# A change to a kernel

A Trainium2 kernel in raw Bass. Each change is traced through the code before it is run; then its result is given, and at the end why.

## The inputs

From the reference program:

~~~python
D_MODEL = 1024
BATCH = 1
SEQ = 512
DEPTH = 1
CHUNK = 64
HEAD_DIM = 64
D_A = 384
HEADS_A = D_A // HEAD_DIM
D_B = 256
HEADS_B = D_B // HEAD_DIM
D_C = 384
HEADS_C = D_C // HEAD_DIM
D_MIX = D_A + D_B + D_C
IN_COLS = 2 * D_A + 3 * D_B + 2 * D_C
CONV_A_WIDTH = 31
CONV_B_WIDTH = 3
SG_BLOCK = 128
PEER_HEADS = 8
D_KEY = 256
N_KEYS = 128
N_EXPERTS = N_KEYS * N_KEYS
TOPK = 16
PEER_BLOCK = 128
PLE_DIM = 256
EPS = 1e-6
DEPTH_2 = 2
N_A_LAYERS = DEPTH_2 // 2
N_B_LAYERS = DEPTH_2 - N_A_LAYERS
SSM_DIM = D_MODEL
SSM_GROUP_DIM = 16
SSM_GROUPS = SSM_DIM // SSM_GROUP_DIM
SSM_STATE = 64
SSM_CHUNK = 128
N_HEADS = 8
Q_BLOCK = 128
REL_BUCKETS = 32
REL_MAX_EXACT = REL_BUCKETS // 2
REL_MAX_DIST = 128
D_FF = 2816
CONV_WIDTH = 3
NEG_INF = -1e30
_drawn_inputs = setup_inputs
def setup_inputs(seed=0):
    out = dict(first_inputs(seed))
    for name, value in second_inputs(seed + 1).items():
        if name != "x":
            out[name + "_2"] = value
    return out
def setup_inputs(seed=0):
    import zlib
    import numpy as np
    out = dict(_drawn_inputs(seed))
    spreads = {}
    factors = {'ln_a_b': 5.007,
     'ln_c_g': 4.753,
     'ln_c_b': 8.0,
     'g_ffn': 5.452,
     'g_ple': 6.415,
     'ssm_norm_2': 5.335,
     'ssm_lambda_re_2': 64.0,
     'k_norm_2': 9.032,
     'attn_norm_2': 2.739,
     'lambda_k1_2': 4.478,
     'lambda_k2_2': 5.076,
     'ple_norm_2': 5.181,
     'subln_2': 3.206,
     'ffn_conv_b_2': 3.332}
    for name, (base, spread) in spreads.items():
        noise = np.random.default_rng([zlib.crc32(name.encode()), seed]).standard_normal(out[name].shape)
        drawn = base * np.exp(spread * noise) if base else spread * noise
        out[name] = __import__('jax').numpy.asarray(drawn.astype(out[name].dtype))
    for name, factor in factors.items():
        out[name] = (out[name] * factor).astype(out[name].dtype)
    return out
~~~

## The kernel

This version passes the check below. Parts that the changes do not touch are left out, as marked.

~~~python
import math
from contextlib import ExitStack
import numpy as np
# ... lines 4 to 9 stand in the diff
AX = mybir.AxisListType.X
P = 128
SEQ, D = 512, 1024
KT = D // P
NT = SEQ // P
EPS = 1e-6
D_A, D_B, D_C = 384, 256, 384
TA, TB, TC = D_A // P, D_B // P, D_C // P
HD = 64
HEADS_C = D_C // HD
CONV_A, CONV_B = 31, 3
HEADS, TOPK, NKEYS = 8, 16, 128
UNITS = NT * HEADS
RING = 8
GROUPS, GC, ST = 64, 16, 64
CH = 8
NCH = SEQ // CH
GT = P // GC
FF = 2816
FT = FF // P
# ... lines 30 to 32 left out
BUCKETS, MAX_DIST = 32, 128
SKEW = 3 * P
# ... lines 35 to 42 left out
    _at += _n
# ... lines 44 to 59 stand in the diff
            SLAB0[name], TILE0[name], SLABS[name], KTILES[name], TILES[name] = s, t, n, k, m
            s += n
            t += m
    def used(s):
        return s - FIRST + 1
    def full(s):
        return s // NSLOT + (1 if s % NSLOT >= FIRST % NSLOT and FIRST < NSLOT else 0)
    NORM = {}
# ... lines 68 to 70 left out
    PLES = [name for name in ("ple_a", "ple0", "ple1") if name in stages]
    ctx = ExitStack()
    with ctx:
        def sb(name, shape, dt=F32):
            return ctx.enter_context(nc.sbuf_tensor(name, shape, dt))
        def sem(name):
            return ctx.enter_context(nc.semaphore(name))
        hT = sb("hT", [P, KT, SEQ])
        aT = sb("aT", [P, KT, SEQ])
        wring = sb("wring", [P, NSLOT, WSLOT])
        cols = sb("cols", [P, NCOLS])
# ... lines 82 to 87 stand in the diff
        swap = consts[:, 3 * P:4 * P]
        ones128 = consts[:, 4 * P:5 * P]
# ... lines 90 to 93 left out
        Z = sb("Z", [P, FT * SEQ])
        R = sb("R", [P, 22528])
        banks = [ctx.enter_context(nc.psum_tensor(f"bank{i}", [P, SEQ], F32)) for i in range(8)]
        def view(arena, at, *shape):
            n = int(np.prod(shape))
            v = arena[:, at:at + n]
            if len(shape) == 2:
                v = v.rearrange("p (a b) -> p a b", b=shape[1])
            elif len(shape) == 3:
                v = v.rearrange("p (a b c) -> p a b c", b=shape[1], c=shape[2])
# ... lines 104 to 109 stand in the diff
            return ap.rearrange("p a b -> p (a b)")
        biasD = nc.dram_tensor("biasD", [P, HEADS * SKEW], F32, kind="Internal")
        uD = nc.dram_tensor("uD", [KT, P, SEQ], F32, kind="Internal")
        yD = nc.dram_tensor("yD", [KT, P, SEQ], F32, kind="Internal")
        stage_done = sem("stage_done")
        loaded = sem("loaded")
        w_full = [sem(f"w_full{i}") for i in range(NSLOT)]
        w_used = sem("w_used")
        mm_done = sem("mm_done")
        evac_done = sem("evac_done")
        sq_ready, sq_used, stat_ready = sem("sq_ready"), sem("sq_used"), sem("stat_ready")
# ... lines 121 to 128 stand in the diff
        cb = view(R, 4208, TB, SEQ)
# ... lines 130 to 136 left out
        vld, in_mm, in_ev = sem("vld"), sem("in_mm"), sem("in_ev")
# ... lines 138 to 150 left out
        s0 = 2 * RING * D + NT * D
# ... lines 152 to 172 left out
        u_full = [sem(f"u_full{i}") for i in range(RING)]
        v_full = [sem(f"v_full{i}") for i in range(RING)]
        u_used, v_used = sem("u_used"), sem("v_used")
        q_cur, sc_mm, sc_used, top_done, ex_done, dots_done, gelu_done, actg_done, diag_done, out_used, idx_ready = [
            sem(n) for n in ("q_cur", "sc_mm", "sc_used", "top_done", "ex_done", "dots_done", "gelu_done",
                             "actg_done", "diag_done", "out_used", "idx_ready")]
        nt_mm, nt_ev, back_mm, back_used = sem("nt_mm"), sem("nt_ev"), sem("back_mm"), sem("back_used")
# ... lines 180 to 187 stand in the diff
        kpow = Z[:, 8384:8384 + 2 * CH]
        jnum = Z[:, 8400:8400 + NCH]
# ... lines 190 to 208 left out
        xpad = view(R, 20736, GT, NCH + 1)
        decay = view(R, 21256, GT, NCH)
# ... lines 211 to 213 left out
        [ssm_loaded, u_stored, u_back, powers_ready, g_ready, e_ready, h_mm, h_ev, bt_mm, t_mm, bt_ev, te_ev, s_v_mm, vs_ready, vp_mm,
         yv_ready, yp_mm, x_ready, y_mm, yo_ev, y_stored, y_back, y_total, ph_ready, tab_ready, prep] = [
# ... lines 216 to 234 stand in the diff
        qh = R[:, 4096:4608]
# ... lines 236 to 246 left out
            sem(n) for n in ("kv_loaded", "a2_ready", "v2_mm", "v2_ev", "gq_ready", "gq_mm", "gq_sqrt", "gq_out",
                             "lam_ready", "lam_exp", "b_mm", "b_ev", "b_stored", "b_back", "at_sc", "rel_ready", "sc_free",
                             "mx_ready", "exp_done", "cb_done", "tr_mm", "tr_ev", "pv_mm", "o_ev", "qh_ready",
                             "vh_ready")]
        GATED = [name for name in ("ple_a", "glu", "ple0", "ple1") if name in stages]
        FFNS = [name for name in ("up0", "up1") if name in stages]
# ... lines 253 to 263 left out
            eng.wait_ge(stage_done, after(name))
# ... lines 265 to 289 stand in the diff
            if stage("w_out"):
                stream("w_out")
            if stage("w_q"):
                sp.wait_ge(stage_done, after("mixer"))
                sp.dma_start(keysT, A["keysT"]).then_inc(keys_loaded, 16)
                sp.dma_start(iota16, A["iota16"]).then_inc(keys_loaded, 16)
# ... lines 296 to 298 left out
            for name in stages:
# ... lines 300 to 326 left out
                                     flat(yD, n).rearrange("(s p j) -> p s j", p=P, j=NCH)).then_inc(y_back, 16)
# ... lines 328 to 338 stand in the diff
                    sp.wait_ge(b_stored, 16)
                    sp.dma_start(near_bias, bass.AP(biasD, P - 1, [[HEADS * SKEW - 1, P], [SKEW, HEADS], [1, 2 * P]]))\
                      .then_inc(b_back, 16)
            sp.wait_ge(stage_done, 4 * len(stages))
            sp.dma_start(A["outT"], hT[:, :, :]).then_inc(out_stored, 16)
            sp.wait_ge(out_stored, 16)
        @block.tensor
        def _(pe):
# ... lines 347 to 350 left out
                              stop=(k == KT - 1)).then_inc(sq_used, 1)
# ... lines 352 to 389 stand in the diff
                    for u in range(NBANK):
# ... lines 391 to 416 stand in the diff
                    if i:
                        pe.wait_ge(g_c, i)
# ... lines 419 to 424 stand in the diff
                        pe.wait_ge(mix_used, 1)
                    for T in range(NT):
                        for hh in range(2):
# ... lines 428 to 430 left out
                            mm = pe.matmul(out, ones_row[0:1, 0:HD], bs_row[0:1, h * P:(h + 1) * P],
                                           start=False, stop=True, tile_position=(0, hh * HD))
# ... lines 433 to 443 stand in the diff
                    for k in range(KT):
                        mm = pe.transpose(banks[6 + k // 4][:, (k % 4) * P:(k % 4 + 1) * P],
                                          aT[:, k, T * P:(T + 1) * P], ident)
                        if k % 4 == 3:
                            mm.then_inc(nt_mm, 1)
                barrier(pe, "w_q")
            if stage("peer"):
# ... lines 451 to 484 left out
                for k in range(KT):
                    if k >= 2:
                        pe.wait_ge(back_used, k - 1)
                    for T in range(NT):
                        mm = pe.transpose(banks[6 + k % 2][:, T * P:(T + 1) * P], acc[:, T, k * P:(k + 1) * P], ident)
                    mm.then_inc(back_mm, 1)
# ... lines 491 to 503 stand in the diff
                    barrier(pe, f"down{i}")
# ... lines 505 to 511 left out
            if stage("final_a"):
                norm_stats(NORM["final_a"])
# ... lines 514 to 520 stand in the diff
                    zero = isinstance(n, int) and n == 0
                    pe.wait_ge(g_ready, n + 1)
                    for half in range(2):
                        if not zero:
                            pe.wait_ge(bt_ev, n * 2 - (1 - half))
                        for g in range(4):
                            mm = pe.transpose(banks[half][:, g * P:(g + 1) * P], row(gmat[:, par, half * 4 + g, :, :]),
# ... lines 528 to 583 left out
                recur(KT - 2, 0)
# ... lines 585 to 612 stand in the diff
                        pe.wait_ge(b_ev, h - 1)
                    pe.matmul(banks[h % 2][:, 0:SKEW], relb[:, h * P:(h + 1) * P], onehot,
                              start=True, stop=True).then_inc(b_mm, 1)
                barrier(pe, "kv")
            if stage("attn"):
                def head(h, first=False):
# ... lines 619 to 628 left out
                    for qt in range(NT):
# ... lines 630 to 643 left out
                        for kt in range(qt + 1):
                            mm = pe.matmul(banks[6][:, qt * P:(qt + 1) * P], vh[:, kt, :],
                                           attT[:, qt % 2, kt, :], start=(kt == 0), stop=(kt == qt))
                        mm.then_inc(pv_mm, 1)
# ... lines 648 to 650 left out
                for h in range(HEADS):
# ... lines 652 to 658 stand in the diff
                ple("ple1")
        @block.scalar
        def _(ac):
# ... lines 662 to 668 left out
            def copies(name, out):
                t0, n = TILE0[name], TILES[name]
                with ac.Fori(0, n // NBANK) as r:
                    for u in range(NBANK):
                        ac.wait_ge(mm_done, r * NBANK + used(t0 + u))
                        ac.activation(out[:, r * NBANK + u, :], banks[u][:, :], ACT.Copy).then_inc(evac_done, 1)
# ... lines 675 to 752 left out
            def sigmoids(name, gate):
                t0 = TILE0[name]
                for n in range(KT):
                    t = t0 + 2 * n + gate
# ... lines 757 to 763 stand in the diff
                barrier(ac, name)
            def feed_forward(i):
                if stage(f"up{i}"):
                    norm_squares(NORM[f"up{i}"])
                    t0, base = TILE0[f"up{i}"], FT * FFNS.index(f"up{i}")
# ... lines 769 to 878 left out
            if stage("glu"):
                sigmoids("glu", 1)
                barrier(ac, "glu")
            feed_forward(0)
            if stage("ple0"):
                ple("ple0")
# ... lines 885 to 890 stand in the diff
                    group_square(2 * b, KQ[:, 2 * b, :])
# ... lines 892 to 926 left out
            if stage("attn_o"):
                barrier(ac, "attn_o")
            feed_forward(1)
            if stage("ple1"):
# ... lines 931 to 943 stand in the diff
                    for u in range(NBANK):
                        ve.wait_ge(mm_done, r * NBANK + used(t0 + u))
                        h = hT[:, r * NBANK + u, :]
                        ve.tensor_tensor(h, h, banks[u][:, :], ALU.add).then_inc(evac_done, 1)
            ve.memset(eps[:, :], EPS)
            ve.memset(ones_row[:, :], 1.0)
# ... lines 950 to 956 stand in the diff
                for i in range(TA):
                    ve.tensor_tensor(ypad[:, i, CONV_A - 1:], zt[:, i, :], zt[:, TA + i, :], ALU.mult)
# ... lines 959 to 1006 left out
# ... lines 1007 to 1012 stand in the diff
                ve.memset(wsT[HD:P, :, 0:HD], 0.0)
                ve.drain().then_inc(v_norm, 1)
                for pr in range(TC):
                    ve.wait_ge(mix_mm, pr + 1)
                    ve.tensor_tensor(y[:, TA + TB + pr, :], banks[6 + pr % 2][:, :], zt[:, 12 + pr, :], ALU.mult)\
# ... lines 1018 to 1023 stand in the diff
                norm_apply(NORM["w_q"], "g_ffn", aT)
                barrier(ve, "w_q")
# ... lines 1026 to 1114 left out
            def gated(name, gate):
                t0, base = TILE0[name], KT * GATED.index(name)
                for n in range(KT):
                    t = t0 + 2 * n
                    ve.wait_ge(mm_done, used(t + 1))
                    ve.wait_ge(sg_ready, base + n + 1)
                    ve.tensor_tensor(pe_in[:, n % 2, :], sg[:, n % 2, :], banks[(t + 1 - gate) % NBANK][:, :],
                                     ALU.mult).then_inc(evac_done, 2)
# ... lines 1123 to 1134 stand in the diff
                        for u in range(2):
                            for gv in range(2):
                                buf, bank = conv[:, u, gv, :], banks[(2 * u + gv) % NBANK]
                                at = (r * 4 + (2 * u + gv)) * 3 + w0
                                ve.wait_ge(c_ready, r * 4 + (2 * base + 2 * u + gv + 1))
# ... lines 1140 to 1142 left out
                                ve.scalar_tensor_tensor(buf[:, 2:], bank[:, 0:SEQ - 2], cols[:, bass.ds(at, 1)],
                                                        buf[:, 2:], ALU.mult, ALU.add).then_inc(evac_done, 1)
                                done = ve.drain()
# ... lines 1146 to 1153 stand in the diff
                    barrier(ve, f"down{i}")
            def group_scale(m, x, gain):
# ... lines 1156 to 1158 left out
                ve.scalar_tensor_tensor(x, x, gain, gi[:, m % 2, :], ALU.mult, ALU.mult).then_inc(gq_out, 1)
# ... lines 1160 to 1169 left out
                ve.drain()
# ... lines 1171 to 1182 stand in the diff
                def each(x, n):
                    return x.unsqueeze(2).broadcast_to([P, GROUPS, n])
# ... lines 1185 to 1223 left out
                mul(bigN, each(fi, GC), bb)
                ve.drain()
# ... lines 1226 to 1233 stand in the diff
                ve.drain()
                ve.tensor_copy(shifts[:, 0:P], ident)
                ve.memset(shifts[:, P:], 0.0)
                ve.drain().then_inc(powers_ready, 1)
                barrier(ve, "ssm_in")
            if stage("ssm"):
# ... lines 1240 to 1249 left out
                def recur(n, par, last=False):
# ... lines 1251 to 1266 left out
                    if not (isinstance(n, int) and n == 0):
                        ve.wait_ge(y_mm, n)
# ... lines 1269 to 1274 stand in the diff
                with ve.Fori(0, KT // 2 - 2) as i:
# ... lines 1276 to 1280 left out
                for n in range(KT):
                    ve.scalar_tensor_tensor(uperm[:, n, :], uperm[:, n, :], col("ssm_d", n), uall[:, n, :],
# ... lines 1283 to 1299 stand in the diff
                ve.drain().then_inc(rel_ready, 1)
                ve.tensor_reduce(lams[:, 0:2, 0], lamt[:, :, :], AX, ALU.add)
# ... lines 1302 to 1308 left out
            if stage("attn"):
# ... lines 1310 to 1350 left out
                for h in range(HEADS):
# ... lines 1352 to 1357 stand in the diff
            if stage("ple1"):
                ple("ple1", "ple_norm1")
        @block.gpsimd
        def _(po):
# ... lines 1362 to 1375 stand in the diff
                def gather(ring, table, arrived, used_up, n, par, i, at):
                    for k in range(TOPK):
                        slot = k % RING
                        if k % 4 == 0 and not (i is None and n == 0 and k < RING):
                            if i is not None:
                                po.wait_ge(beats, i * (2 * BEATS) + (par * BEATS + at + k // 4 + 1))
                            po.wait_ge(used_up, n * TOPK + (k - RING + 4))
# ... lines 1383 to 1400 left out
            for name in stages[1 + stages.index("peer") if "peer" in stages else 1:]:
                if name in ("mixer", "w_out", "w_q", "peer"):
                    continue
                def matrices(n, par):
                    grp = bass.ds(n * GT, GT)
                    for dst, a1, b1, a2, b2, i0, op, used_up, count, ready in (
# ... lines 1407 to 1411 left out
                        dst = dst[:, par, :, :, :]
                        po.tensor_tensor(dst, a1[:, grp, i0:i0 + CH].unsqueeze(3).broadcast_to([P, GT, CH, GC]),
                                         b1[:, grp, :].unsqueeze(2).broadcast_to([P, GT, CH, GC]), ALU.mult)
                        po.tensor_tensor(gtmp, a2[:, grp, i0:i0 + CH].unsqueeze(3).broadcast_to([P, GT, CH, GC]),
                                         b2[:, grp, :].unsqueeze(2).broadcast_to([P, GT, CH, GC]), ALU.mult)
# ... lines 1417 to 1422 stand in the diff
# ... lines 1423 to 1427 left out
                if name == "attn":
                    def head(h, first=False):
# ... lines 1430 to 1435 left out
                        if not first:
                            po.wait_ge(pv_mm, h * 4)
                            tick()
                        po.tensor_copy(vh, vt[:, :, bass.ds(h * P, P)])
                        po.drain().then_inc(vh_ready, 1)
                    head(0, True)
                    with po.Fori(0, HEADS - 1) as i:
# ... lines 1443 to 1456 stand in the diff
def _buckets():
# ... lines 1458 to 1463 left out
def _lay_out(inputs):
    f = np.float32
    g = {k: np.asarray(v) for k, v in inputs.items()}
    def slabs(w):
        k, m = w.shape
        return np.ascontiguousarray(w.reshape(k // P, P, m // P, P).transpose(2, 1, 0, 3).reshape(m // P, P, k))
    def tiles(x):
        return np.ascontiguousarray(x.reshape(x.shape[0] // P, P, -1).transpose(1, 0, 2))
    def column(v):
# ... lines 1473 to 1480 stand in the diff
    out["w_out"], out["w_q"] = slabs(g["w_out"][0]), slabs(g["w_q"][0])
# ... lines 1482 to 1491 left out
        up = slabs(g["ffn_w_up_2"][i])
# ... lines 1493 to 1501 left out
    glu = slabs(permuted(g["ssm_w_glu_2"][0], 0))
# ... lines 1503 to 1511 left out
    out["ssm_k"] = np.ascontiguousarray(np.broadcast_to(powers, (P, 2 * CH)))
# ... lines 1513 to 1519 stand in the diff
    rb = g["rel_bias_2"]
    out["relb"] = np.ascontiguousarray(np.broadcast_to(rb[:, :, None], (BUCKETS, HEADS, P)))
    onehot = np.zeros((BUCKETS + 1, SKEW), f)
# ... lines 1523 to 1527 left out
    half = np.arange(P) // HD
    consts = [np.eye(P), np.full((P, P), 1.0 / D), (half[:, None] == half[None]) / HD,
              np.roll(np.eye(P), HD, axis=0), np.full((P, P), 1.0 / P), np.where(half, 1.0, -1.0)[:, None]]
# ... lines 1531 to 1545 left out
def kernel(**inputs):
# ... lines 1547 to 1550 left out
    A = {}
    for name, shape in _ins().items():
        assert arrays[name].shape == shape, (name, arrays[name].shape, shape)
        A[name] = nc.dram_tensor(name + "_dram", shape, F32, kind="ExternalInput").ap()
    A["outT"] = nc.dram_tensor("outT_dram", (P, KT, SEQ), F32, kind="ExternalOutput").ap()
# ... lines 1556 to 1559 left out
~~~

## The check

Each version is built for the chip and then run in the instruction-level simulator with its race detector on. The run must end, and the outputs must be finite and agree with the reference within bounds. A version can fail by a data race, a semaphore race, a deadlock, NaN or inf, wrong values, a read of memory that it has not written, or a refusal by the build. The simulator fills memory that was never written with NaN and refuses most reads of bytes that still belong to an earlier tile. The race detector takes semaphore waits and drains, with what follows from them, as order. Queue order serves between TensorE's matmuls and transposes, except in the row-tile case below; on another engine it does not order a compute instruction's write after an earlier compute instruction's read, whatever the distance. It also counts as data races, when nothing orders them, two engines on one PSUM bank and 32-partition quadrant, reads included; two matmuls from different row tiles of one tiling mode into one bank and quadrant; and two Pool instructions in which different Q7 cores both read or both write the same 16 partitions, the cores being counted from each operand's start partition. A wait on an engine's compute instruction covers its earlier compute instructions. Most reads of SBUF or PSUM bytes last written under another tensor's name are refused, padding included.

## Change 1, to the kernel above

~~~diff
--- before.py
+++ after.py
@@ -4,6 +4,7 @@
 import concourse.bass as bass
 from concourse import mybir
 F32 = mybir.dt.float32
+F16, BF16 = mybir.dt.float16, mybir.dt.bfloat16
 U32 = mybir.dt.uint32
 ALU = mybir.AluOpType
 ACT = mybir.ActivationFunctionType
@@ -44,16 +45,17 @@
 NCOLS = _at
 WSLOT = 11 * P
 NSLOT = NBANK = 4
-LAYERS = [("w_in", 15, 8, 15), ("w_out", 8, 8, 8), ("w_q", 16, 8, 16), ("ple_a", 8, 10, 16), ("ssm_in", 8, 8, 8),
-          ("glu", 16, 8, 16), ("up0", 44, 8, 44), ("down0", 16, 11, 8), ("ple0", 8, 10, 16), ("w_k", 8, 8, 8),
+NSPLIT = 2
+LAYERS = [("w_in", 18, 8, 18), ("w_out", 8, 8, 8), ("w_q", 16, 8, 16), ("ple_a", 8, 10, 16), ("ssm_in", 8, 8, 8),
+          ("glu", 16, 8, 16), ("up0", 44, 8, 44), ("down0", 16, 11, 8), ("ple0", 8, 10, 16), ("w_k", 8, 8, 8), ("w_v", 8, 8, 8),
           ("attn_q", 8, 8, 8), ("attn_o", 8, 8, 8), ("up1", 44, 8, 44), ("down1", 16, 11, 8), ("ple1", 8, 10, 16)]
 STAGES = ["setup", "mixer", "w_out", "w_q", "peer", "ple_a", "final_a", "ssm_in", "ssm", "glu",
           "up0", "down0", "ple0", "kv", "attn", "attn_o", "up1", "down1", "ple1"]
-LAYER_STAGE = {"w_in": "mixer", "w_k": "kv", "attn_q": "kv"}
+LAYER_STAGE = {"w_in": "mixer", "w_k": "kv", "w_v": "kv", "attn_q": "kv"}
 def build(nc, A, first=0, last=99):
     stages = [s for i, s in enumerate(STAGES) if i == 0 or first <= i <= last]
     SLAB0, TILE0, SLABS, KTILES, TILES = {}, {}, {}, {}, {}
-    FIRST = 1 if "mixer" in stages else NSLOT
+    FIRST = 2 if "mixer" in stages else NSLOT
     s = t = FIRST
     for name, n, k, m in LAYERS:
         if LAYER_STAGE.get(name, name) in stages:
@@ -82,6 +84,7 @@
         rstd = sb("rstd", [P, 2, SEQ])
         sq = sb("sq", [P, 2, SEQ])
         consts = sb("consts", [P, 5 * P + 1])
+        xt = sb("xt", [P, 2, SEQ])
         ident = consts[:, 0:P]
         onesD = consts[:, P:2 * P]
         blk64 = consts[:, 2 * P:3 * P]
@@ -104,6 +107,13 @@
             elif len(shape) == 4:
                 v = v.rearrange("p (a b c d) -> p a b c d", b=shape[1], c=shape[2], d=shape[3])
             return v
+        def parts_of(arena, at, tiles, width):
+            v = arena[:, at:at + tiles * width].bitcast(F16)
+            return v.rearrange("p (k h n) -> p k h n", h=2, n=width)
+        def low(ap):
+            return ap.bitcast(BF16)
+        xs = parts_of(R, 14848, KT, SEQ)
+        wsp = parts_of(R, 18944, NSPLIT, WSLOT)
         def col(name, i=0, n=1):
             return cols[:, COLS[name] + i:COLS[name] + i + n]
         def row(ap):
@@ -121,8 +131,7 @@
         rs_ready, a_ready = sem("rs_ready"), sem("a_ready")
         setup_ready = sem("setup_ready")
         out_stored = sem("out_stored")
-        zt = view(Z, 0, 15, SEQ)
-        wv = view(Z, 15 * SEQ, KT, D_C)
+        zt = view(Z, 0, 18, SEQ)
         ypad = view(R, 0, TA, SEQ + CONV_A - 1)
         ca = view(R, 1632, TA, SEQ)
         mpad = view(R, 3168, TB, SEQ + CONV_B - 1)
@@ -180,8 +189,11 @@
         pT = view(R, 0, 2, SEQ)
         sg = view(R, 1024, 2, SEQ)
         pe_in = view(R, 2048, 2, SEQ)
-        p_loaded, sg_ready = sem("p_loaded"), sem("sg_ready")
-        beat, beats = sb("beat", [P, 2]), sem("beats")
+        ps = parts_of(R, 3072, 2, SEQ)
+        p_loaded, sg_ready, p_split = sem("p_loaded"), sem("sg_ready"), sem("p_split")
+        split_done, x_split = sem("split_done"), sem("x_split")
+        SPLITS = [name for name in ("w_out", "glu", "attn_o") if name in stages]
+        beat, beats = sb("beat", [P, 3]), sem("beats")
         uperm = view(Z, 0, KT, SEQ)
         uall = view(Z, KT * SEQ, KT, SEQ)
         spar = view(Z, 8192, 3, GROUPS)
@@ -216,19 +228,18 @@
             sem(n) for n in ("ssm_loaded", "u_stored", "u_back", "powers_ready", "g_ready", "e_ready", "h_mm", "h_ev", "bt_mm", "t_mm",
                              "bt_ev", "te_ev", "s_v_mm", "vs_ready", "vp_mm", "yv_ready", "yp_mm", "x_ready",
                              "y_mm", "yo_ev", "y_stored", "y_back", "y_total", "ph_ready", "tab_ready", "prep")]
-        ffz = view(Z, 0, FT, SEQ)
+        ffz = parts_of(Z, 0, FT, SEQ)
         conv = view(R, 0, 2, 2, SEQ)
         c_ready, g_conv, g_act, prod_done = [sem(n) for n in ("c_ready", "g_conv", "g_act", "prod_done")]
         KQ = view(Z, 0, 2 * HEADS, SEQ)
         vt = view(R, 0, NT, D)
-        a2 = view(R, 4096, KT, SEQ)
-        wvv = view(R, 8192, KT, D)
-        gs = view(R, 16384, 2, SEQ)
-        gi = view(R, 17408, 2, SEQ)
-        relb = R[0:BUCKETS + 1, 18432:18432 + HEADS * P]
-        onehot = R[0:BUCKETS + 1, 19456:19456 + SKEW]
-        lamv = view(R, 19840, 4, HD)
-        lams = view(R, 20096, 8, 1)
+        a2s = parts_of(R, 4096, KT, SEQ)
+        vf = view(R, 8192, KT, SEQ)
+        gs, gi = rstd, xt
+        relb = R[0:BUCKETS + 1, 12288:12288 + HEADS * P]
+        onehot = R[0:BUCKETS + 1, 13312:13312 + SKEW]
+        lamv = view(R, 13696, 4, HD)
+        lams = view(R, 13952, 8, 1)
         bias_sb = view(Z, 8192, HEADS, SKEW)
         near_bias = view(R, 20480, HEADS, 2 * P)
         nlam, sub1, lamt = sb("nlam", [P, 1]), sb("sub1", [P, 1]), sb("lamt", [P, 2, HD])
@@ -265,25 +276,26 @@
         @block.sync
         def _(sp):
             def stream(name):
-                n, s0 = SLABS[name], SLAB0[name]
+                s0, n = SLAB0[name], SLABS[name]
                 k = KTILES[name] * P
                 W = A[name]
-                if s0 % NSLOT or n % NSLOT:
-                    for s in range(s0, s0 + n):
-                        if s - NSLOT >= FIRST:
-                            sp.wait_ge(w_used, used(s - NSLOT + 1))
-                        sp.dma_start(wring[:, s % NSLOT, 0:k], W[s - s0]).then_inc(w_full[s % NSLOT], 16)
+                straight = n if s0 % NSLOT or n % NSLOT else NSLOT if s0 - NSLOT < FIRST else 0
+                for i in range(straight):
+                    s = s0 + i
+                    if s - NSLOT >= FIRST:
+                        sp.wait_ge(split_done, used(s - NSLOT))
+                    sp.dma_start(wring[:, s % NSLOT, 0:k], W[i]).then_inc(w_full[s % NSLOT], 16)
+                if straight == n:
                     return
-                with sp.Fori(0, n // NSLOT) as r:
+                with sp.Fori(0, (n - straight) // NSLOT) as r:
                     for u in range(NSLOT):
-                        sp.wait_ge(w_used, r * NSLOT + used(s0 + u - NSLOT + 1))
-                        sp.dma_start(wring[:, u, 0:k], W[r * NSLOT + u]).then_inc(w_full[u], 16)
+                        sp.wait_ge(split_done, r * NSLOT + used(s0 + straight + u - NSLOT))
+                        sp.dma_start(wring[:, u, 0:k], W[r * NSLOT + (straight + u)]).then_inc(w_full[u], 16)
             sp.dma_start(hT[:, :, :], A["xT"]).then_inc(loaded, 16)
             sp.dma_start(cols[:, :], A["cols"]).then_inc(loaded, 16)
             sp.dma_start(consts[:, :], A["consts"]).then_inc(loaded, 16)
             if stage("mixer"):
                 stream("w_in")
-                sp.dma_start(wv, A["w_v_in"]).then_inc(vld, 16)
                 sp.dma_start(wsT, A["wsT"]).then_inc(vld, 16)
                 sp.dma_start(vrows, A["vrows"]).then_inc(vld, 16)
                 sp.dma_start(bs_row, A["b_s"]).then_inc(vld, 16)
@@ -328,11 +340,11 @@
                 if name == "kv":
                     stream("w_k")
                     sp.wait_ge(stage_done, after(before))
-                    sp.dma_start(wvv, A["w_v"]).then_inc(kv_loaded, 16)
                     sp.dma_start(relb[0:BUCKETS, :].rearrange("b (h p) -> b h p", p=P), A["relb"])\
                       .then_inc(kv_loaded, 16)
                     sp.dma_start(onehot, A["onehot"]).then_inc(kv_loaded, 16)
                     sp.dma_start(lamv, A["lam"]).then_inc(kv_loaded, 16)
+                    stream("w_v")
                     stream("attn_q")
                     sp.wait_ge(b_ev, HEADS)
                     sp.dma_start(biasD.ap().rearrange("p (h m) -> p h m", m=SKEW), bias_sb).then_inc(b_stored, 16)
@@ -352,38 +364,44 @@
             def free_bank(t, r, step):
                 if step or t - NBANK >= FIRST:
                     pe.wait_ge(evac_done, r * step + used(t - NBANK))
-            def product(bank, slot, k0, n, x, norm, first_of_slab=True):
+            PARTS = ((0, 0), (0, 1), (1, 0))
+            def product(bank, slot, k0, n, x, ready=None, base=0, start=True, stop=True, first_of_slab=True):
                 for k in range(n):
-                    if norm is not None:
-                        pe.wait_ge(a_ready, KT * norm + k + 1)
-                    mm = pe.matmul(bank[:, :], wring[:, slot, (k0 + k) * P:(k0 + k + 1) * P], x[:, k, :],
-                                   start=(k == 0), stop=(k == n - 1))
-                    if k == 0 and first_of_slab:
-                        mm.then_inc(w_used, 1)
+                    if ready is not None:
+                        pe.wait_ge(ready, base + k + 1)
+                    for p, (i, j) in enumerate(PARTS):
+                        w, v = wsp[:, slot, i, (k0 + k) * P:(k0 + k + 1) * P], x[:, k, j, :]
+                        mm = pe.matmul(bank[:, :], low(w) if i else w, low(v) if j else v,
+                                       start=(start and k == 0 and p == 0), stop=(stop and k == n - 1 and p == 2))
+                        if k == 0 and p == 0 and first_of_slab:
+                            mm.then_inc(w_used, 1)
                 return mm
-            def plain(name, x, norm=None):
+            def plain(name, x, ready=None, base=0):
                 n, s0, t0, kt = SLABS[name], SLAB0[name], TILE0[name], KTILES[name]
                 if s0 % NSLOT or n % NSLOT:
                     for i in range(n):
                         s, t = s0 + i, t0 + i
-                        pe.wait_ge(w_full[s % NSLOT], 16 * full(s))
+                        pe.wait_ge(split_done, used(s))
                         free_bank(t, 0, 0)
-                        product(banks[t % NBANK], s % NSLOT, 0, kt, x, norm if i == 0 else None).then_inc(mm_done, 1)
+                        product(banks[t % NBANK], s % NSPLIT, 0, kt, x, ready if i == 0 else None, base)\
+                            .then_inc(mm_done, 1)
                     return
                 with pe.Fori(0, n // NSLOT) as r:
                     for u in range(NSLOT):
-                        pe.wait_ge(w_full[u], r * 16 + 16 * full(s0 + u))
+                        pe.wait_ge(split_done, r * NSLOT + used(s0 + u))
                         free_bank(t0 + u, r, NSLOT)
-                        product(banks[u], u, 0, kt, x, norm if u == 0 else None).then_inc(mm_done, 1)
-            def paired(name, x, norm):
+                        product(banks[u], u % NSPLIT, 0, kt, x, ready if u == 0 else None, base).then_inc(mm_done, 1)
+            def paired(name, x, ready, base):
                 n, s0, t0 = SLABS[name], SLAB0[name], TILE0[name]
                 with pe.Fori(0, n // NSLOT) as r:
                     for u in range(NSLOT):
-                        pe.wait_ge(w_full[u], r * 16 + 16 * full(s0 + u))
+                        pe.wait_ge(split_done, r * NSLOT + used(s0 + u))
                         free_bank(t0 + 2 * u, r, 2 * NSLOT)
-                        product(banks[2 * u % NBANK], u, 0, KT, x, norm if u == 0 else None).then_inc(mm_done, 1)
+                        product(banks[2 * u % NBANK], u % NSPLIT, 0, KT, x, ready if u == 0 else None, base)\
+                            .then_inc(mm_done, 1)
                         free_bank(t0 + 2 * u + 1, r, 2 * NSLOT)
-                        product(banks[(2 * u + 1) % NBANK], u, KT, 2, pT, None, False).then_inc(mm_done, 1)
+                        product(banks[(2 * u + 1) % NBANK], u % NSPLIT, KT, 2, ps, first_of_slab=False)\
+                            .then_inc(mm_done, 1)
             def halves(name, x):
                 n, s0, t0, kt = SLABS[name], SLAB0[name], TILE0[name], KTILES[name]
                 with pe.Fori(0, n // (2 * NSLOT)) as r:
@@ -391,26 +409,22 @@
                         free_bank(t0 + u, r, NBANK)
                         for half in range(2):
                             v = 2 * u + half
-                            pe.wait_ge(w_full[v % NSLOT], r * 32 + 16 * full(s0 + v))
-                            for k in range(kt):
-                                mm = pe.matmul(banks[u][:, :], wring[:, v % NSLOT, k * P:(k + 1) * P],
-                                               x[:, half * kt + k, :], start=(v % 2 == 0 and k == 0),
-                                               stop=(half == 1 and k == kt - 1))
-                                if k == 0:
-                                    mm.then_inc(w_used, 1)
+                            pe.wait_ge(split_done, r * (2 * NSLOT) + used(s0 + v))
+                            mm = product(banks[u], v % NSPLIT, 0, kt, x[:, half * kt:(half + 1) * kt, :, :],
+                                         start=(half == 0), stop=(half == 1))
                         mm.then_inc(mm_done, 1)
             pe.wait_ge(loaded, 48)
             barrier(pe, "setup")
             if stage("mixer"):
                 norm_stats(NORM["mixer"])
-                plain("w_in", aT, NORM["mixer"])
-                pe.wait_ge(vld, 64)
+                plain("w_in", xs, a_ready, KT * NORM["mixer"])
+                pe.wait_ge(evac_done, used(TILE0["w_in"] + 17))
                 for T in range(NT):
                     if T >= 2:
                         pe.wait_ge(v_ev, T - 1)
-                    for k in range(KT):
-                        mm = pe.matmul(banks[6 + T % 2][:, 0:D_C], aT[:, k, T * P:(T + 1) * P], wv[:, k, :],
-                                       start=(k == 0), stop=(k == KT - 1))
+                    for k in range(TC):
+                        mm = pe.transpose(banks[6 + T % 2][:, k * P:(k + 1) * P], zt[:, 15 + k, T * P:(T + 1) * P],
+                                          ident)
                     mm.then_inc(v_mm, 1)
                 pe.wait_ge(conv_ready, 1)
                 for i in range(TA):
@@ -419,6 +433,7 @@
                     pe.matmul(banks[4][:, :], blk64, ca[:, i, :], start=True, stop=True).then_inc(gm_mm, 1)
                     pe.wait_ge(g_sq, i + 1)
                     pe.matmul(banks[5][:, :], blk64, sq[:, i % 2, :], start=True, stop=True).then_inc(gm_mm, 1)
+                pe.wait_ge(vld, 48)
                 pe.wait_ge(v_norm, 1)
                 for pr in range(TC):
                     if pr == 2:
@@ -433,11 +448,11 @@
                     mm.then_inc(mix_mm, 1)
                 barrier(pe, "mixer")
             if stage("w_out"):
-                plain("w_out", y)
+                plain("w_out", xs, x_split, KT * SPLITS.index("w_out"))
                 barrier(pe, "w_out")
             if stage("w_q"):
                 norm_stats(NORM["w_q"])
-                plain("w_q", aT, NORM["w_q"])
+                plain("w_q", xs, a_ready, KT * NORM["w_q"])
                 for T in range(NT):
                     if T >= 1:
                         pe.wait_ge(nt_ev, 2 * T)
@@ -491,13 +506,13 @@
                 barrier(pe, "peer")
             def ple(name):
                 norm_stats(NORM[name])
-                pe.wait_ge(p_loaded, 16 * (PLES.index(name) + 1))
-                paired(name, aT, NORM[name])
+                pe.wait_ge(p_split, PLES.index(name) + 1)
+                paired(name, xs, a_ready, KT * NORM[name])
                 barrier(pe, name)
             def feed_forward(i):
                 if stage(f"up{i}"):
                     norm_stats(NORM[f"up{i}"])
-                    plain(f"up{i}", aT, NORM[f"up{i}"])
+                    plain(f"up{i}", xs, a_ready, KT * NORM[f"up{i}"])
                     barrier(pe, f"up{i}")
                 if stage(f"down{i}"):
                     halves(f"down{i}", ffz)
@@ -514,7 +529,7 @@
                 barrier(pe, "final_a")
             if stage("ssm_in"):
                 norm_stats(NORM["ssm_in"])
-                plain("ssm_in", aT, NORM["ssm_in"])
+                plain("ssm_in", xs, a_ready, KT * NORM["ssm_in"])
                 barrier(pe, "ssm_in")
             if stage("ssm"):
                 def input_matrices(n, par):
@@ -585,28 +600,28 @@
                 recur(KT - 1, 1, True)
                 barrier(pe, "ssm")
             if stage("glu"):
-                plain("glu", aT)
+                plain("glu", xs, x_split, KT * SPLITS.index("glu"))
                 barrier(pe, "glu")
             feed_forward(0)
             if stage("ple0"):
                 ple("ple0")
             if stage("kv"):
                 norm_stats(NORM["kv"])
-                plain("w_k", aT, NORM["kv"])
-                pe.wait_ge(a2_ready, KT)
-                plain("attn_q", a2)
-                pe.wait_ge(kv_loaded, 64)
+                plain("w_k", xs, a_ready, KT * NORM["kv"])
+                plain("w_v", xs)
+                plain("attn_q", a2s, a2_ready, 0)
                 for T in range(NT):
                     for c in range(2):
                         b = 2 * T + c
                         if b >= 2:
                             pe.wait_ge(v2_ev, b - 1)
-                        for k in range(KT):
-                            mm = pe.matmul(banks[6 + c][:, :], aT[:, k, T * P:(T + 1) * P],
-                                           wvv[:, k, c * SEQ:(c + 1) * SEQ], start=(k == 0), stop=(k == KT - 1))
+                        for k in range(4):
+                            mm = pe.transpose(banks[6 + c][:, k * P:(k + 1) * P], vf[:, 4 * c + k, T * P:(T + 1) * P],
+                                              ident)
                         mm.then_inc(v2_mm, 1)
                         group_stat(2 * b, blk64)
                         group_stat(2 * b + 1, blk64)
+                pe.wait_ge(kv_loaded, 48)
                 pe.wait_ge(rel_ready, 1)
                 for h in range(HEADS):
                     if h >= 2:
@@ -652,7 +667,7 @@
                     group_stat(2 * HEADS + h, ones128)
                 barrier(pe, "attn")
             if stage("attn_o"):
-                plain("attn_o", aT)
+                plain("attn_o", xs, x_split, KT * SPLITS.index("attn_o"))
                 barrier(pe, "attn_o")
             feed_forward(1)
             if stage("ple1"):
@@ -757,7 +772,8 @@
                     ac.wait_ge(mm_done, used(t))
                     if n >= 2:
                         ac.wait_ge(evac_done, used(t0 + 2 * n - 3))
-                    ac.activation(sg[:, n % 2, :], banks[t % NBANK][:, :], ACT.Sigmoid).then_inc(sg_ready, 1)
+                    ac.activation(sg[:, n % 2, :], banks[t % NBANK][:, :], ACT.Sigmoid)\
+                      .then_inc(sg_ready, 1)
             def ple(name):
                 norm_squares(NORM[name])
                 sigmoids(name, 0)
@@ -885,6 +901,7 @@
             if stage("kv"):
                 norm_squares(NORM["kv"])
                 copies("w_k", KQ[:, 0:HEADS, :])
+                copies("w_v", vf)
                 copies("attn_q", KQ[:, HEADS:, :])
                 ac.drain()
                 for b in range(2 * NT):
@@ -931,13 +948,26 @@
                 ple("ple1")
         @block.vector
         def _(ve):
-            def norm_apply(i, gains, out):
+            def split_tile(dst, src):
+                ve.drain()
+                ve.tensor_copy(dst[:, 0, :], src)
+                ve.drain()
+                return ve.tensor_tensor(low(dst[:, 1, :]), src, dst[:, 0, :], ALU.subtract)
+            def norm_scale(i):
                 ve.wait_ge(rs_ready, i + 1)
                 ve.reciprocal(rstd[:, 0, :], rstd[:, 1, :])
                 ve.drain()
+            def norm_tiles(gains, parts, ready, out=None):
                 for k in range(KT):
-                    ve.scalar_tensor_tensor(out[:, k, :], hT[:, k, :], col(gains, k), rstd[:, 0, :],
-                                            ALU.mult, ALU.mult).then_inc(a_ready, 1)
+                    t = xt[:, k % 2, :] if out is None else out[:, k, :]
+                    ve.scalar_tensor_tensor(t, hT[:, k, :], col(gains, k), rstd[:, 0, :], ALU.mult, ALU.mult)
+                    split_tile(parts[:, k, :, :], t).then_inc(ready, 1)
+            def norm_apply(i, gains, out=None):
+                norm_scale(i)
+                norm_tiles(gains, xs, a_ready, out)
+            def split_input(src):
+                for k in range(KT):
+                    split_tile(xs[:, k, :, :], src[:, k, :]).then_inc(x_split, 1)
             def residual(name):
                 t0, n = TILE0[name], TILES[name]
                 with ve.Fori(0, n // NBANK) as r:
@@ -950,7 +980,7 @@
             ve.wait_ge(loaded, 48)
             barrier(ve, "setup")
             if stage("mixer"):
-                norm_apply(NORM["mixer"], "g_mix", aT)
+                norm_apply(NORM["mixer"], "g_mix")
                 ve.memset(ypad[:, :, 0:CONV_A - 1], 0.0)
                 ve.memset(mpad[:, :, 0:CONV_B - 1], 0.0)
                 ve.wait_ge(evac_done, used(TILE0["w_in"] + 2 * TA - 1))
@@ -1007,6 +1037,7 @@
                 ve.drain()
                 ve.tensor_tensor(vg, vg, vstat[:, 0, :].unsqueeze(2).broadcast_to([P, G, HD]), ALU.mult)
                 ve.drain()
+                ve.wait_ge(vld, 48)
                 ve.tensor_tensor(vtok, vtok, vrows[:, 0, :].unsqueeze(1).broadcast_to([P, NT, D_C]), ALU.mult)
                 ve.drain()
                 ve.tensor_tensor(vtok, vtok, vrows[:, 1, :].unsqueeze(1).broadcast_to([P, NT, D_C]), ALU.add)
@@ -1018,6 +1049,7 @@
                       .then_inc(mix_used, 1)
                 barrier(ve, "mixer")
             if stage("w_out"):
+                split_input(y)
                 residual("w_out")
                 barrier(ve, "w_out")
             if stage("w_q"):
@@ -1123,12 +1155,16 @@
                     ve.drain()
                     ve.tensor_tensor(hT[:, n, :], hT[:, n, :], pe_in[:, n % 2, :], ALU.add)
             def ple(name, gains):
-                norm_apply(NORM[name], gains, aT)
+                norm_apply(NORM[name], gains)
+                ve.wait_ge(p_loaded, 16 * (PLES.index(name) + 1))
+                split_tile(ps[:, 0, :, :], pT[:, 0, :])
+                split_tile(ps[:, 1, :, :], pT[:, 1, :])
+                ve.drain().then_inc(p_split, 1)
                 gated(name, 0)
                 barrier(ve, name)
             def feed_forward(i):
                 if stage(f"up{i}"):
-                    norm_apply(NORM[f"up{i}"], f"ffn_norm{i}", aT)
+                    norm_apply(NORM[f"up{i}"], f"ffn_norm{i}")
                     base = FT * FFNS.index(f"up{i}")
                     w0 = COLS[f"ffn_w{i}"]
                     with ve.Fori(0, FT // 2) as r:
@@ -1146,8 +1182,9 @@
                                 if gv == 0:
                                     done.then_inc(g_conv, 1)
                             ve.wait_ge(g_act, r * 2 + (base + u + 1))
-                            ve.tensor_tensor(ffz[:, r * 2 + u, :], conv[:, u, 0, :], conv[:, u, 1, :],
+                            ve.tensor_tensor(xt[:, u, :], conv[:, u, 0, :], conv[:, u, 1, :],
                                              ALU.mult).then_inc(prod_done, 1)
+                            split_tile(ffz[:, r * 2 + u, :, :], xt[:, u, :])
                     barrier(ve, f"up{i}")
                 if stage(f"down{i}"):
                     residual(f"down{i}")
@@ -1171,12 +1208,15 @@
             if stage("ple_a"):
                 ple("ple_a", "g_ple")
             if stage("final_a"):
-                norm_apply(NORM["final_a"], "g_final", hT)
+                norm_scale(NORM["final_a"])
+                for k in range(KT):
+                    ve.scalar_tensor_tensor(hT[:, k, :], hT[:, k, :], col("g_final", k), rstd[:, 0, :],
+                                            ALU.mult, ALU.mult).then_inc(a_ready, 1)
                 barrier(ve, "final_a")
             def mul(out, a, b):
                 ve.tensor_tensor(out, a, b, ALU.mult)
             if stage("ssm_in"):
-                norm_apply(NORM["ssm_in"], "ssm_norm", aT)
+                norm_apply(NORM["ssm_in"], "ssm_norm")
                 dt, ld, th, fr, fi, den, nr, ab, th8, decay8, tmp = [small[:, i, :] for i in range(11)]
                 lr, li = spar[:, 0, :], spar[:, 1, :]
                 G16 = [P, GROUPS, 2 * CH]
@@ -1226,8 +1266,6 @@
                 mul(bb, each(fr, GC), bb)
                 mul(bbp, each(fr, GC), bbp)
                 ve.tensor_scalar(row(Cm), row(Cm), nsgn[:, :], None, ALU.mult)
-                ve.memset(xpad[:, :, 0:1], 0.0)
-                ve.memset(decay[:, :, 0:1], 0.0)
                 ve.drain()
                 ve.tensor_tensor(bb, bb, bigP, ALU.add)
                 ve.tensor_tensor(bbp, bbp, bigN, ALU.subtract)
@@ -1269,6 +1307,8 @@
                     ve.tensor_tensor(xpad[:, :, 1:], t1.rearrange("p (g j) -> p g j", j=NCH),
                                      t2.rearrange("p (g j) -> p g j", j=NCH), ALU.subtract)
                     ve.drain().then_inc(x_ready, 1)
+                ve.memset(xpad[:, :, 0:1], 0.0)
+                ve.memset(decay[:, :, 0:1], 0.0)
                 angles(0)
                 recur(0, 0)
                 recur(1, 1)
@@ -1283,17 +1323,16 @@
                                             ALU.mult, ALU.add).then_inc(y_total, 1)
                 barrier(ve, "ssm")
             if stage("glu"):
+                split_input(aT)
                 gated("glu", 1)
                 barrier(ve, "glu")
             feed_forward(0)
             if stage("ple0"):
                 ple("ple0", "ple_norm0")
             if stage("kv"):
-                norm_apply(NORM["kv"], "kv_norm", aT)
-                for k in range(KT):
-                    ve.scalar_tensor_tensor(a2[:, k, :], hT[:, k, :], col("attn_norm", k), rstd[:, 0, :],
-                                            ALU.mult, ALU.mult).then_inc(a2_ready, 1)
-                ve.wait_ge(kv_loaded, 64)
+                norm_apply(NORM["kv"], "kv_norm")
+                norm_tiles("attn_norm", a2s, a2_ready)
+                ve.wait_ge(kv_loaded, 48)
                 ve.memset(relb[BUCKETS:BUCKETS + 1, :], NEG)
                 ve.tensor_tensor(lamt[:, :, :], lamv[:, 0:4:2, :], lamv[:, 1:4:2, :], ALU.mult)
                 ve.tensor_scalar(sub1[:, :], col("subln"), 1.0 - LAM_INIT, None, ALU.mult)
@@ -1352,6 +1391,7 @@
                     group_scale(2 * HEADS + h, aT[:, h, :], sub1[:, :])
                 barrier(ve, "attn")
             if stage("attn_o"):
+                split_input(aT)
                 residual("attn_o")
                 barrier(ve, "attn_o")
             feed_forward(1)
@@ -1362,14 +1402,37 @@
             def tick():
                 po.tensor_tensor(beat[:, 0:1], beat[:, 1:2], beat[:, 1:2], ALU.add)
                 po.drain()
-            po.memset(beat[:, :], 0.0)
+            def split(name):
+                s0, n, w = SLAB0[name], SLABS[name], KTILES[name] * P
+                def slab(s, r=0):
+                    src, slot = wring[:, s % NSLOT, 0:w], s % NSPLIT
+                    po.wait_ge(w_full[s % NSLOT], r * 16 + 16 * full(s))
+                    if not (isinstance(r, int) and s - NSPLIT < FIRST):
+                        po.wait_ge(w_used, r * NSLOT + used(s - NSPLIT + 1))
+                    po.tensor_tensor(wsp[:, slot, 0, 0:w], src, one.broadcast_to([P, w]), ALU.mult)
+                    po.drain()
+                    po.tensor_tensor(low(wsp[:, slot, 1, 0:w]), src, wsp[:, slot, 0, 0:w], ALU.subtract)
+                    po.drain().then_inc(split_done, 1)
+                straight = n if s0 % NSLOT or n % NSLOT else NSLOT if s0 - NSPLIT < FIRST else 0
+                for i in range(straight):
+                    slab(s0 + i)
+                if straight < n:
+                    with po.Fori(0, (n - straight) // NSLOT) as r:
+                        for u in range(NSLOT):
+                            slab(s0 + straight + u, r)
+            one = beat[:, 2:3]
+            po.memset(beat[:, 0:2], 0.0)
+            po.memset(one, 1.0)
             po.drain()
             barrier(po, "setup")
             if stage("mixer"):
+                split("w_in")
                 barrier(po, "mixer")
             if stage("w_out"):
+                split("w_out")
                 barrier(po, "w_out")
             if stage("w_q"):
+                split("w_q")
                 barrier(po, "w_q")
             if stage("peer"):
                 BEATS = 2 * TOPK // 4
@@ -1417,6 +1480,11 @@
                         po.drain()
                         po.tensor_tensor(dst, dst, gtmp, op)
                         po.drain().then_inc(ready, 1)
+                if name in ("ple_a", "ssm_in", "glu", "up0", "down0", "ple0", "attn_o", "up1", "down1", "ple1"):
+                    split(name)
+                if name == "kv":
+                    for layer in ("w_k", "w_v", "attn_q"):
+                        split(layer)
                 if name == "ssm_in":
                     po.wait_ge(powers_ready, 1)
                     matrices(0, 0)
@@ -1443,14 +1511,14 @@
                         head(i + 1)
                 barrier(po, name)
 def _ins():
-    shapes = {"xT": (P, KT, SEQ), "cols": (P, NCOLS), "consts": (P, 5 * P + 1), "w_v_in": (P, KT, D_C),
+    shapes = {"xT": (P, KT, SEQ), "cols": (P, NCOLS), "consts": (P, 5 * P + 1),
               "wsT": (P, HEADS_C, P), "vrows": (P, 2, D_C), "b_s": (1, HEADS_C * P), "keysT": (P, 2 * HEADS, P),
               "iota16": (P, TOPK), "expert_u": (NKEYS * NKEYS, D), "expert_v": (NKEYS * NKEYS, D)}
     for name, n, k, _ in LAYERS:
         shapes[name] = (n, P, k * P)
     for name in ("ple_a", "ple0", "ple1"):
         shapes["p_" + name] = (P, 2, SEQ)
-    shapes.update({"w_v": (P, KT, D), "ssm_par": (P, 3, GROUPS), "ssm_bc": (P, 4, GROUPS, GC),
+    shapes.update({"ssm_par": (P, 3, GROUPS), "ssm_bc": (P, 4, GROUPS, GC),
                    "ssm_k": (P, 2 * CH), "ssm_j": (P, NCH), "lam": (P, 4, HD), "relb": (BUCKETS, HEADS, P),
                    "onehot": (BUCKETS + 1, SKEW)})
     return shapes
@@ -1473,8 +1541,7 @@
         return v.reshape(-1, P).T
     out = {"xT": tiles(g["x"][0].T)}
     w_in = g["w_in"][0]
-    out["w_in"] = slabs(w_in[:, :15 * P])
-    out["w_v_in"] = tiles(w_in[:, 15 * P:])
+    out["w_in"] = slabs(w_in)
     out["wsT"] = np.ascontiguousarray(g["w_s"][0].transpose(2, 0, 1))
     out["vrows"] = np.ascontiguousarray(np.broadcast_to(np.stack([g["ln_c_g"][0], g["ln_c_b"][0]]), (P, 2, D_C)))
     out["b_s"] = g["b_s"][0].reshape(1, -1)
@@ -1513,7 +1580,7 @@
     out["ssm_j"] = np.ascontiguousarray(np.broadcast_to(np.arange(NCH, dtype=f), (P, NCH)))
     nk = 2 * HEADS * HD
     out["w_k"] = slabs(g["kv_w_2"][:, :nk])
-    out["w_v"] = tiles(g["kv_w_2"][:, nk:])
+    out["w_v"] = slabs(g["kv_w_2"][:, nk:])
     out["attn_q"], out["attn_o"] = slabs(g["attn_w_q_2"][0]), slabs(g["attn_w_o_2"][0])
     lam = np.stack([g[f"lambda_{x}_2"][0] for x in ("q1", "k1", "q2", "k2")])
     out["lam"] = np.ascontiguousarray(np.broadcast_to(lam, (P, 4, HD)))
~~~

### Trace

1. Hunks in order.
- Adds F16/BF16 and NSPLIT=2. `w_in` becomes 18 slabs, `w_v` becomes a streamed layer, and FIRST=2.
- New `xt` [P,2,SEQ]; `xs` at R 14848; `wsp` at R 18944.
- `zt` grows to 18 tiles and `wv` goes. `ps` at R 3072; semaphores `p_split`, `split_done`, `x_split`; `beat` [P,3].
- `ffz` becomes fp16 parts. `a2s`, `vf`, `relb`, `onehot`, `lamv`, `lams` move; `gs, gi = rstd, xt`.
- `stream` waits on `split_done`. PE does three products per K tile, and its V products become transposes.
- Vector splits activations. The `xpad`/`decay` memsets move into `ssm`. Pool splits weights.
- Host layouts follow.

2. Space in R. `xs` is 8*512=4096 words, 14848..18944. `wsp` is 2*1408=2816 words, 18944..21760, below 22528. `ps` is 3072..4096, just after `pe_in` (2048..3072). In kv: `vt` 0..4096, `a2s` 4096..8192, `vf` 8192..12288, `relb` to 13312, `onehot` to 13696, `lamv` to 13952, `lams` to 13960. These are disjoint from `xs`. `zt` ends at 9216 in Z, and `ffz` is 22*512=11264 words, exactly Z.

3. SBUF total. The printed tensors take 205316 bytes per partition (hT and aT 32768, wring 22528, rstd, sq and xt 12288, consts 2564, Z 45056, R 90112). The usable space is about 212,800. That leaves about 7,500 bytes for `cols` and small tensors, some of whose lines are left out; the total cannot be formed. `xt` adds only 4096.

4. Slab counters with FIRST=2. `w_in` has s0=2, so 2%4 is nonzero and it runs straight. Slab 2: `full` = 0+1, threshold 16 on w_full[2]. Slab 4: slot 0, full 1. Slab 6: slot 2, full 2. The DMA of slab 6 waits `split_done` >= used(2)=1. The last slab, 19, waits used(15)=14. `w_out` starts at 20, a multiple of 4, and every later layer adds a multiple of 4 slabs and tiles, so the Fori slots stay static. The counts hold.

5. Does Pool overwrite a `wsp` slot still being read? Slab s waits `w_used` >= used(s-1), raised by the first matmul of slab s-1. The Trainium skill's TensorE page says matmuls start and complete in program order, so all matmuls of slab s-2, the previous user of slot s%2, have finished. In `paired` the second product has `first_of_slab=False`, so the count stays one per slab. The first slabs, 2 and 3, skip the wait. In a Fori r is not an int, so the wait stays: `w_out` r=0 u=0 waits used(19)=18, which the last `w_in` slab supplies.

6. Could the ring deadlock? PE slab s needs split s; Pool split s needs PE's start on s-1; SP's load of s needs split s-4. The chain descends. In kv, SP blocks in `stream("w_k")` before the `relb` DMAs. Vector reaches `ve.wait_ge(kv_loaded, 48)` only after both norm passes, so w_k can drain. `wsT` now follows `w_in` as before, and PE waits `vld` only after the convolution statistics.

7. Pool's own hazards: high part, `po.drain()`, low part, drain with `split_done`. `one` is memset and drained before setup ends. All operands are SBUF and 128 partitions, so each core keeps its own.

8. Vector's own hazards. `split_tile` drains before the cast and again before the subtract. `xt[:, 0, :]` is read at k=6 and rewritten at the next even trip; the drains at k=7 stand between. In the feed-forward loop, `xt[:, 1, :]` from k=7 is rewritten only after `done = ve.drain()`. Across trips the conv drains separate it again.

9. `gs = rstd` while `rstd[:, 0, :]` still serves `norm_tiles("attn_norm", ...)`? Scalar reaches group squares only after `copies("attn_q", ...)`, whose matmuls wait `a2_ready` to 8. The last of those increments follows the last read of rstd. `gi = xt` is written by Vector after `ve.drain().then_inc(rel_ready, 1)` if the omitted group calls follow it, as the printed order suggests.

10. V transposes. In the mixer PE waits used(TILE0+17) = 18 evacuations, so all of `zt[:, 15+k]` is present if Scalar evacuates 18 tiles by plain copy; those lines are left out. In kv, the last `attn_q` tile waits `evac_done` for `attn_q` tile 3, so every `w_v` tile is already in `vf`. Banks 6 and 7 keep their `v_ev`/`v2_ev` waits.

11. Waits removed with blocks: `vld` 64 becomes 48 for three DMAs; Vector, which reads `vrows` and zeroes part of `wsT`, gains its own `ve.wait_ge(vld, 48)`. `kv_loaded` is 48 for three DMAs. PE's `p_loaded` becomes `p_split`, raised on a drain after both `ps` tiles.

12. `near_bias` (20480..22528) overlaps `wsp`. Its DMA follows `b_stored`, which follows `b_ev`; those matmuls stand after `attn_q` on PE, so `wsp` reads are done. `xpad` (20736) and `decay` (21256) overlap `wsp` too, and the memsets move past the ssm_in barrier, which settles that. Drains inside `recur` come before `x_ready`; `angles` is left out.

13. `keysT` and `iota16` are loaded during w_out/w_q, when `wsp` is live. Their placement is left out; if `iota16` lay at `s0` in R (20480) it would collide. The load waits for the mixer's end, which would suit a place in Z over `zt` equally well. No printed line shows a conflict.

14. Values. High fp16 (11 bits) plus a bf16 remainder leaves about 2^-20 relative error; the dropped low*low term is about 2^-22 or less. Normalised inputs and gains sit far from fp16's top of 65504. Accumulation starts only at k=0, p=0, and `halves` starts only at half 0. The Trainium skill does not say whether fp16 and bf16 operands may meet in one matmul; it forbids nothing there.

15. Weighing. The riskiest new access is Pool's rewrite of a `wsp` slot, closed by `po.wait_ge(w_used, r * NSLOT + used(s - NSPLIT + 1))`. What remains open lies in unseen placements in R during the mixer, w_q and ssm_in, where a data race would come first. The forecast is that it passes.

Verdict before the run: it passes the check (chance of passing: 66 in 100).

### Result

The version passed the check.

## Why change 1 passed

A near version was refused by the build:

~~~text
AssertionError: tensor_tensor on nc.gpsimd: max with in0 dt.float32, in1 dt.float32 and out dt.float16 has no Pool-engine datapath: with a floating-point out the Pool engine runs only pow, or add, subtract and mult on floating-point inputs (neuron-cc: NCC_IBIR766 "the Pool engine only supports pow/add/subtract/mult for float TensorTensor", or NCC_IXCG966 / NCC_IXCG083 when in0 is a 32- or 64-bit integer); use nc.vector.tensor_tensor
  line 1400, in build: @block.gpsimd
  line 1427, in _: split("w_in")
  line 1418, in split: one(s0 + i)
  line 1412, in one: po.tensor_tensor(wsp[:, slot, 0, 0:w], src, src, ALU.max)
~~~

From that version to this one:

~~~diff
--- before.py
+++ after.py
@@ -194,5 +194,5 @@
         split_done, x_split = sem("split_done"), sem("x_split")
         SPLITS = [name for name in ("w_out", "glu", "attn_o") if name in stages]
-        beat, beats = sb("beat", [P, 2]), sem("beats")
+        beat, beats = sb("beat", [P, 3]), sem("beats")
         uperm = view(Z, 0, KT, SEQ)
         uall = view(Z, KT * SEQ, KT, SEQ)
@@ -1405,10 +1405,10 @@
             def split(name):
                 s0, n, w = SLAB0[name], SLABS[name], KTILES[name] * P
-                def one(s, r=0):
+                def slab(s, r=0):
                     src, slot = wring[:, s % NSLOT, 0:w], s % NSPLIT
                     po.wait_ge(w_full[s % NSLOT], r * 16 + 16 * full(s))
                     if not (isinstance(r, int) and s - NSPLIT < FIRST):
                         po.wait_ge(w_used, r * NSLOT + used(s - NSPLIT + 1))
-                    po.tensor_tensor(wsp[:, slot, 0, 0:w], src, src, ALU.max)
+                    po.tensor_tensor(wsp[:, slot, 0, 0:w], src, one.broadcast_to([P, w]), ALU.mult)
                     po.drain()
                     po.tensor_tensor(low(wsp[:, slot, 1, 0:w]), src, wsp[:, slot, 0, 0:w], ALU.subtract)
@@ -1416,10 +1416,12 @@
                 straight = n if s0 % NSLOT or n % NSLOT else NSLOT if s0 - NSPLIT < FIRST else 0
                 for i in range(straight):
-                    one(s0 + i)
+                    slab(s0 + i)
                 if straight < n:
                     with po.Fori(0, (n - straight) // NSLOT) as r:
                         for u in range(NSLOT):
-                            one(s0 + straight + u, r)
-            po.memset(beat[:, :], 0.0)
+                            slab(s0 + straight + u, r)
+            one = beat[:, 2:3]
+            po.memset(beat[:, 0:2], 0.0)
+            po.memset(one, 1.0)
             po.drain()
             barrier(po, "setup")
~~~

The place where a break was nearest is Pool's new weight split, which must round float32 slabs to fp16 on an engine with few float operations. The near version used `po.tensor_tensor(wsp[:, slot, 0, 0:w], src, src, ALU.max)` and the build refused it: `max` "with in0 dt.float32, in1 dt.float32 and out dt.float16 has no Pool-engine datapath". The message states the deciding rule: with a floating-point output, Pool runs only pow, or add, subtract and mult on floating-point inputs.

This version writes the same fp16 copy with `one.broadcast_to([P, w]), ALU.mult`. Multiplying by 1.0 leaves only the rounding to fp16, and the remainder uses `ALU.subtract`, which is also on the list. The constant is real: `beat` is `[P, 3]`, `po.memset(one, 1.0)` fills column 2, and `po.drain()` precedes the setup barrier. `tick` touches only columns 0 and 1.

Order then rests on `po.wait_ge(w_used, r * NSLOT + used(s - NSPLIT + 1))`. The first matmul of slab s-1 raises that count, and the Trainium skill's TensorE page says matmuls complete in program order, so slab s-2 has left slot `s % NSPLIT`. In the other direction, `split_done` on a drain holds back both PE and the reload of `wring`.

The trace in hindsight. The forecast was right. Step 5 decided the ordering: `w_out` at s=20 waits used(19)=18, which the last `w_in` slab supplies. No step that bears on the result is false; step 1 is loose in saying that `a2s` and `vf` move, since `a2s` keeps the start of `a2` at 4096 and `vf` is new, at the start of `wvv`, 8192. Step 7 covered drains, memory and partitions of the split but left the operation and dtypes on Pool untested, which is where the near version failed.

Step 9 rested on omitted group calls, step 10 on omitted evacuations, step 13 on the unseen place of `iota16`, and step 14 on an assumed range below 65504 and on mixed fp16 and bf16 operands being accepted. The pass settles these for the build and the simulator, together with the space total left open in step 3; a chip was not run.

To carry over. When a change moves a cast or split onto Pool, check each `tensor_tensor` operation against its output dtype: by the build's message, a floating-point output allows only pow, or add, subtract and mult on floating-point inputs. Then check that any constant operand added to fit that list is written and drained before its first read.
